# Moving the 64-row decode tile from the last tile group to the first, with the setup staging for the relative bias and sub-keys relocated

A Trainium2 kernel in raw Bass, reviewed for correctness before it was run.

## The reference

~~~python
import jax
import jax.numpy as jnp
from jax import lax
import numpy as np
D_MODEL = 1024
BATCH = 1
SEQ = 1024
DEPTH = 1
DEC_BATCH = 1
DEC_SEQ = 64
PAST_LEN = 1024
CHUNK = 64
N_PAST_CHUNKS = 8
ATTN_REACH = N_PAST_CHUNKS * CHUNK
BAND = (N_PAST_CHUNKS + 1) * CHUNK
N_HEADS_A = 8
HEAD_DIM_A = 64
D_ATTN = N_HEADS_A * HEAD_DIM_A
REL_CLIP = 256
N_REL = 2 * REL_CLIP + 1
ATTN_SCALE = HEAD_DIM_A ** -0.5
N_HEADS_B = 4
DK_B = 128
DV_B = 128
D_RNN = N_HEADS_B * DK_B
IN_WIDTHS = (D_ATTN, D_ATTN, D_ATTN, D_RNN, D_RNN, D_RNN, D_RNN, D_MODEL, D_MODEL)
D_IN = sum(IN_WIDTHS)
IN_SPLITS = tuple(sum(IN_WIDTHS[:i + 1]) for i in range(len(IN_WIDTHS) - 1))
PEER_HEADS = 8
N_KEYS = 128
N_EXPERTS = N_KEYS * N_KEYS
PEER_HALF = 128
PEER_TOPK = 16
PEER_BLOCK = 128
EPS = 1e-6
kernel_name = 'streaming_hybrid_bandattn_hgrn2_peer'
def rmsnorm(x, gain):
    xf = x.astype(jnp.float32)
    y = xf * lax.rsqrt(jnp.mean(xf * xf, axis=-1, keepdims=True) + EPS)
    return (y * gain.astype(jnp.float32)).astype(x.dtype)
def mixer_proj(x, norm_g, w_in, lb):
    b, t, _ = x.shape
    z = rmsnorm(x, norm_g) @ w_in
    q_a, k_a, v_a, f_b, i_b, q_b, g_b, gate_a, gate_b = jnp.split(z, IN_SPLITS, axis=-1)
    def heads_a(a):
        return a.reshape(b, t, N_HEADS_A, HEAD_DIM_A)
    def heads_b(a):
        return a.reshape(b, t, N_HEADS_B, -1).transpose(0, 2, 1, 3).astype(jnp.float32)
    lbh = lb.reshape(N_HEADS_B, 1, DK_B)
    fg = lbh + (1.0 - lbh) * jax.nn.sigmoid(heads_b(f_b))
    logf = jnp.log(fg)
    k_b = 1.0 - fg
    qb = jax.nn.silu(heads_b(q_b))
    vb = heads_b(i_b)
    return heads_a(q_a), heads_a(k_a), heads_a(v_a), qb, k_b, vb, logf, g_b, gate_a, gate_b
def band_attention_prompt(q, k, v, rel_bias):
    b, s, h, d = q.shape
    nc = s // CHUNK
    qc = q.reshape(b, nc, CHUNK, h, d)
    pad = ((0, 0), (ATTN_REACH, 0), (0, 0), (0, 0))
    kc = jnp.pad(k, pad).reshape(b, nc + N_PAST_CHUNKS, CHUNK, h, d)
    vc = jnp.pad(v, pad).reshape(b, nc + N_PAST_CHUNKS, CHUNK, h, d)
    kb = jnp.concatenate([kc[:, i:i + nc] for i in range(N_PAST_CHUNKS + 1)], axis=2)
    vb = jnp.concatenate([vc[:, i:i + nc] for i in range(N_PAST_CHUNKS + 1)], axis=2)
    t_idx = jnp.arange(CHUNK)[:, None]
    j_idx = jnp.arange(BAND)[None, :]
    dist = ATTN_REACH + t_idx - j_idx
    bias = rel_bias[:, jnp.clip(dist, -REL_CLIP, REL_CLIP) + REL_CLIP].astype(jnp.float32)
    key_pos = (jnp.arange(nc)[:, None] - N_PAST_CHUNKS) * CHUNK + j_idx
    scores = jnp.einsum('bnthd,bnjhd->bnhtj', qc, kb).astype(jnp.float32) * ATTN_SCALE + bias
    scores = jnp.where((key_pos >= 0)[None, :, None, None, :], scores, -jnp.inf)
    p = jax.nn.softmax(scores, axis=-1).astype(v.dtype)
    return jnp.einsum('bnhtj,bnjhd->bnthd', p, vb).reshape(b, s, h, d)
def band_attention_step(q, k_new, v_new, k_cache, v_cache, rel_bias):
    past = k_cache.shape[1]
    t = q.shape[1]
    keys = jnp.concatenate([k_cache.astype(k_new.dtype), k_new], axis=1)
    vals = jnp.concatenate([v_cache.astype(v_new.dtype), v_new], axis=1)
    dist = past + jnp.arange(t)[:, None] - jnp.arange(past + t)[None, :]
    bias = rel_bias[:, jnp.clip(dist, -REL_CLIP, REL_CLIP) + REL_CLIP].astype(jnp.float32)
    scores = jnp.einsum('bthd,bjhd->bhtj', q, keys).astype(jnp.float32) * ATTN_SCALE + bias
    p = jax.nn.softmax(scores, axis=-1).astype(vals.dtype)
    return jnp.einsum('bhtj,bjhd->bthd', p, vals)
def hgrn2_chunk(s0, q, k, v, logf):
    t = q.shape[2]
    cum = jnp.cumsum(logf, axis=2)
    causal = jnp.arange(t)[:, None] >= jnp.arange(t)[None, :]
    decay = jnp.exp(jnp.where(causal[..., None], cum[:, :, :, None, :] - cum[:, :, None, :, :], -jnp.inf))
    attn = jnp.einsum('bhtk,bhsk,bhtsk->bhts', q, k, decay)
    o = jnp.einsum('bhtk,bhkv->bhtv', q * jnp.exp(cum), s0) + jnp.einsum('bhts,bhsv->bhtv', attn, v)
    last = cum[:, :, -1:, :]
    s_new = jnp.exp(last[:, :, 0, :])[..., None] * s0 + jnp.einsum('bhsk,bhsv->bhkv', k * jnp.exp(last - cum), v)
    return s_new, o
def hgrn2_prompt(q, k, v, logf):
    b, h, s, _ = q.shape
    nc = s // CHUNK
    def to_chunks(a):
        return a.reshape(b, h, nc, CHUNK, a.shape[-1]).transpose(2, 0, 1, 3, 4)
    s0 = jnp.zeros((b, h, DK_B, DV_B), jnp.float32)
    def step(state, inp):
        return hgrn2_chunk(state, *inp)
    s_fin, o = lax.scan(step, s0, (to_chunks(q), to_chunks(k), to_chunks(v), to_chunks(logf)))
    return s_fin, o.transpose(1, 2, 0, 3, 4).reshape(b, h, s, DV_B)
def peer(x, w_query, sub_keys, u_tab, v_tab):
    shp = x.shape
    xt = x.reshape(-1, D_MODEL)
    n = xt.shape[0]
    q = (xt @ w_query).reshape(n, PEER_HEADS, 2, PEER_HALF)
    s = jnp.einsum('nhpd,phkd->nhpk', q, sub_keys).astype(jnp.float32)
    sv, si = lax.top_k(s, PEER_TOPK)
    comb = (sv[:, :, 0, :, None] + sv[:, :, 1, None, :]).reshape(n, PEER_HEADS, PEER_TOPK * PEER_TOPK)
    cv, ci = lax.top_k(comb, PEER_TOPK)
    i1 = jnp.take_along_axis(si[:, :, 0], ci // PEER_TOPK, axis=-1)
    i2 = jnp.take_along_axis(si[:, :, 1], ci % PEER_TOPK, axis=-1)
    idx = i1 * N_KEYS + i2
    gate = jax.nn.softmax(cv, axis=-1)
    pad = (-n) % PEER_BLOCK
    nb = (n + pad) // PEER_BLOCK
    xt_p = jnp.pad(xt, ((0, pad), (0, 0))).reshape(nb, PEER_BLOCK, D_MODEL)
    idx_p = jnp.pad(idx, ((0, pad), (0, 0), (0, 0))).reshape(nb, PEER_BLOCK, PEER_HEADS, PEER_TOPK)
    gate_p = jnp.pad(gate, ((0, pad), (0, 0), (0, 0))).reshape(nb, PEER_BLOCK, PEER_HEADS, PEER_TOPK)
    def block(args):
        xb, ib, gb = args
        hid = jax.nn.gelu(jnp.einsum('nd,nhkd->nhk', xb, u_tab[ib]).astype(jnp.float32), approximate=False)
        return jnp.einsum('nhk,nhkd->nd', (gb * hid).astype(v_tab.dtype), v_tab[ib])
    out = lax.map(block, (xt_p, idx_p, gate_p))
    return out.reshape(-1, D_MODEL)[:n].reshape(shp).astype(x.dtype)
def finish_layer(x, o_a, o_b, g_b, gate_a, gate_b, hgrn_g, w_a, w_b, w_out,
                 norm_ffn, w_query, sub_keys, u_tab, v_tab):
    b, t, _ = x.shape
    oa = o_a.reshape(b, t, D_ATTN)
    ob = o_b.transpose(0, 2, 1, 3)
    ob = ob * lax.rsqrt(jnp.mean(ob * ob, axis=-1, keepdims=True) + EPS) * hgrn_g.astype(jnp.float32)
    ob = ob * jax.nn.silu(g_b.reshape(b, t, N_HEADS_B, DV_B).astype(jnp.float32))
    ob = ob.reshape(b, t, D_RNN).astype(x.dtype)
    merged = jax.nn.sigmoid(gate_a) * (oa @ w_a) + jax.nn.sigmoid(gate_b) * (ob @ w_b)
    h = x + merged @ w_out
    return h + peer(rmsnorm(h, norm_ffn), w_query, sub_keys, u_tab, v_tab)
def setup_inputs(seed: int = 0) -> dict:
    key = jax.random.key(seed)
    ks = jax.random.split(key, 20)
    def nrm(k, shape, scale):
        return jax.random.normal(k, shape, jnp.float32) * scale
    a_len = min(ATTN_REACH, PAST_LEN)
    return {
        'x_prompt': nrm(ks[0], (BATCH, SEQ, D_MODEL), 1.0),
        'x_sample': nrm(ks[1], (DEC_BATCH, DEC_SEQ, D_MODEL), 1.0),
        'cache_attn_k': nrm(ks[2], (DEPTH, DEC_BATCH, a_len, N_HEADS_A, HEAD_DIM_A), 1.0),
        'cache_attn_v': nrm(ks[3], (DEPTH, DEC_BATCH, a_len, N_HEADS_A, HEAD_DIM_A), 1.0),
        'state_hgrn': nrm(ks[4], (DEPTH, DEC_BATCH, N_HEADS_B, DK_B, DV_B), 0.5),
        'norm_mix': 1.0 + nrm(ks[5], (DEPTH, D_MODEL), 0.05),
        'w_in': nrm(ks[6], (DEPTH, D_MODEL, D_IN), D_MODEL ** -0.5),
        'rel_bias': nrm(ks[7], (DEPTH, N_HEADS_A, N_REL), 0.2),
        'lb_logits': nrm(ks[8], (DEPTH + 1, D_RNN), 0.1),
        'hgrn_norm': 1.0 + nrm(ks[9], (DEPTH, N_HEADS_B, DV_B), 0.05),
        'w_branch_a': nrm(ks[10], (DEPTH, D_ATTN, D_MODEL), D_ATTN ** -0.5),
        'w_branch_b': nrm(ks[11], (DEPTH, D_RNN, D_MODEL), D_RNN ** -0.5),
        'w_out': nrm(ks[12], (DEPTH, D_MODEL, D_MODEL), D_MODEL ** -0.5),
        'norm_ffn': 1.0 + nrm(ks[13], (DEPTH, D_MODEL), 0.05),
        'peer_query': nrm(ks[14], (DEPTH, D_MODEL, PEER_HEADS * 2 * PEER_HALF), D_MODEL ** -0.5),
        'peer_subkeys': nrm(ks[15], (DEPTH, 2, PEER_HEADS, N_KEYS, PEER_HALF), PEER_HALF ** -0.5),
        'peer_u': nrm(ks[16], (DEPTH, N_EXPERTS, D_MODEL), D_MODEL ** -0.5),
        'peer_v': nrm(ks[17], (DEPTH, N_EXPERTS, D_MODEL), PEER_HEADS ** -0.5),
        'norm_final': 1.0 + nrm(ks[18], (D_MODEL,), 0.05),
    }
def reference(x_prompt, x_sample, cache_attn_k, cache_attn_v, state_hgrn, norm_mix, w_in, rel_bias,
              lb_logits, hgrn_norm, w_branch_a, w_branch_b, w_out, norm_ffn, peer_query, peer_subkeys,
              peer_u, peer_v, norm_final):
    lb_all = jnp.cumsum(jax.nn.softmax(lb_logits.astype(jnp.float32), axis=0), axis=0)
    xp = x_prompt
    xs = x_sample
    keep = min(ATTN_REACH, x_prompt.shape[1])
    kp_rows, vp_rows, sp_states = [], [], []
    ks_rows, vs_rows, ss_states = [], [], []
    for l in range(DEPTH):
        lb = lb_all[l]
        qa, ka, va, qb, kb, vb, logf, gb, ga_gate, gb_gate = mixer_proj(xp, norm_mix[l], w_in[l], lb)
        oa = band_attention_prompt(qa, ka, va, rel_bias[l])
        s_fin, ob = hgrn2_prompt(qb, kb, vb, logf)
        kp_rows.append(ka[:, ka.shape[1] - keep:])
        vp_rows.append(va[:, va.shape[1] - keep:])
        sp_states.append(s_fin.astype(x_prompt.dtype))
        xp = finish_layer(xp, oa, ob, gb, ga_gate, gb_gate, hgrn_norm[l], w_branch_a[l], w_branch_b[l],
                          w_out[l], norm_ffn[l], peer_query[l], peer_subkeys[l], peer_u[l], peer_v[l])
        qa, ka, va, qb, kb, vb, logf, gb, ga_gate, gb_gate = mixer_proj(xs, norm_mix[l], w_in[l], lb)
        oa = band_attention_step(qa, ka, va, cache_attn_k[l], cache_attn_v[l], rel_bias[l])
        s_new, ob = hgrn2_chunk(state_hgrn[l].astype(jnp.float32), qb, kb, vb, logf)
        ks_rows.append(ka)
        vs_rows.append(va)
        ss_states.append(s_new.astype(x_sample.dtype))
        xs = finish_layer(xs, oa, ob, gb, ga_gate, gb_gate, hgrn_norm[l], w_branch_a[l], w_branch_b[l],
                          w_out[l], norm_ffn[l], peer_query[l], peer_subkeys[l], peer_u[l], peer_v[l])
    y_prompt = rmsnorm(xp, norm_final)
    y_sample = rmsnorm(xs, norm_final)
    new_k_prompt = jnp.stack(kp_rows, axis=0)
    new_v_prompt = jnp.stack(vp_rows, axis=0)
    new_state_prompt = jnp.stack(sp_states, axis=0)
    new_k_sample = jnp.stack(ks_rows, axis=0)
    new_v_sample = jnp.stack(vs_rows, axis=0)
    new_state_sample = jnp.stack(ss_states, axis=0)
    return (y_prompt, y_sample, new_k_prompt, new_v_prompt, new_state_prompt, new_k_sample, new_v_sample, new_state_sample)
_drawn_inputs = setup_inputs
def setup_inputs(seed=0):
    import zlib
    import numpy as np
    out = dict(_drawn_inputs(seed))
    spreads = {}
    factors = {'rel_bias': 3.104}
    for name, (base, spread) in spreads.items():
        noise = np.random.default_rng([zlib.crc32(name.encode()), seed]).standard_normal(out[name].shape)
        drawn = base * np.exp(spread * noise) if base else spread * noise
        out[name] = jnp.asarray(drawn.astype(out[name].dtype))
    for name, factor in factors.items():
        out[name] = (out[name] * factor).astype(out[name].dtype)
    return out
~~~

## The kernel before

This version passed the check below.

Parts that the change does not touch are left out, as marked.

~~~python
from contextlib import ExitStack
import concourse.bass as bass
from concourse import mybir
F32 = mybir.dt.float32
U32 = mybir.dt.uint32
ALU = mybir.AluOpType
ACT = mybir.ActivationFunctionType
AX = mybir.AxisListType.X
P = 128
D = 1024
DK = D // P
SEQ = 1024
DEC = 64
CH = 64
HA = 8
DA = 512
CB = DA // P
HB = 4
EPS = 1e-6
NREL = 513
CLIP = 256
REACH = 512
WIN = 640
SCALE = 64 ** -0.5
NEG = -1e30
LOWEST = -3.0e38
NEXP = 16384
PH = 8
TOPK = 16
NL = 6
LEVELS = [32, 16, 8, 4, 2, 1]
SAMPLE = 8
GROUPS = [[(0, 128, 0)], [(1, 128, 0), (2, 128, 128)], [(3, 128, 0), (4, 128, 128)],
          [(5, 128, 0), (6, 128, 128)], [(SAMPLE, 64, 0), (7, 128, 64)]]
NG = len(GROUPS)
NT = sum(len(g) for g in GROUPS)
WG = 256
MOST = max(len(g) for g in GROUPS)
SG = [g for g in range(NG) if any(t[0] == SAMPLE for t in GROUPS[g])][0]
KV = 6
NW = 3
R = 14
ND = 6
LISTS = 4
ALL_ON_PE = "IF"
NONE_ON_PE = ""
def width(g):
    return sum(t[1] for t in GROUPS[g])
def heads_in(tid):
    return PH // 2 if tid == SAMPLE else PH
TILES = [t for g in GROUPS for t in g]
HEAD = [(tn, h) for tn, t in enumerate(TILES) for h in range(heads_in(t[0]))]
FIRST = [HEAD.index((tn, 0)) for tn in range(NT)]
HEADS = len(HEAD)
def last_head(q):
    return q + 1 == HEADS or HEAD[q + 1][1] == 0
def tiles_to(g):
    return sum(len(t) for t in GROUPS[:g])
def slices(g):
    nt = len(GROUPS[g])
    nh = sum(heads_in(t[0]) for t in GROUPS[g])
    a = [6.0, 2.5, 0.5, 1.5, 0.5, 3.0] + [2.0] * nt
    b = [1.7] * (8 + 2 * nt) + [2.0]
    c = [1.8] * (2 * (HA * nt + 3))
    d = [1.5] + [1.3] * 16 + [0.5]
    e = [1.7] * (8 + 4 * nt) + [0.5]
    f = ([2.5, 2.5, 3.0, 4.5, 2.0] + [2.3, 1.5, 1.2, 2.0] * HB + [1.0, 0.5, 2.0, 1.5]) * nt
    gg = [1.3] * 16 + [0.5]
    h = [1.7] * (4 * nt) + [0.5, 2.5, 0.5, 1.5, 3.0] + [1.5] * nt
    before = [(s, x) for s, costs in zip("ABCDEFGHI", (a, b, c, d, e, f, gg, h, [4.0])) for x in costs]
    return before + [("I", 1.5)] * (6 * nh), len(before) + 6
def units():
    out = []
    ended = {}
    for m in range(HEADS + 2):
        now = []
        for k in range(TOPK):
            now.append(("R", m, k))
            if k == 2 and 1 <= m <= HEADS:
                now.append(("G", m - 1, 0))
            if k == 9 and 1 <= m <= HEADS:
                now.append(("W", m - 1, 0))
        if m >= 2 and last_head(m - 2):
            now.append(("S", HEAD[m - 2][0], 0))
            ended[HEAD[m - 2][0]] = m
        for tn, last in ended.items():
            if m - last < 3:
                now.append(("F", tn, m - last))
        out.append(now)
    out.append([("F", NT - 1, 1), ("F", NT - 1, 2)])
    return out
def order():
    work = units()
    for stage, _ in slices(0)[0][:slices(0)[1]]:
        yield 0, stage, None
    m = 0
    for g in range(NG):
        todo = [(g, stage, c) for stage, c in slices(g)[0][slices(g)[1]:]]
        if g + 1 < NG:
            todo += [(g + 1, stage, c) for stage, c in slices(g + 1)[0][:slices(g + 1)[1]]]
        last = m + sum(heads_in(t[0]) for t in GROUPS[g])
        items = [it for now in work[m:last] for it in now]
        total = sum(c for _, _, c in todo) * (1 if g + 1 < NG else 2.5)
        spent = at = 0
        for n, it in enumerate(items):
            while at < len(todo) and spent <= total * n / len(items):
                yield todo[at][0], todo[at][1], None
                spent += todo[at][2]
                at += 1
            yield None, None, it
        for q, stage, _ in todo[at:]:
            yield q, stage, None
        m = last
    for now in work[m:]:
        for it in now:
            yield None, None, it
def split_rows():
    out = [[] for _ in range(HEADS)]
    stage = ""
    left = len(slices(NG - 1)[0])
    for g, s, it in order():
        if it is None:
            stage = s
            left -= g == NG - 1
        elif it[0] == "R" and it[1] >= 2:
            every = stage in ALL_ON_PE and left > 0
            if every or (it[2] % 2 and (stage not in NONE_ON_PE or left == 0)):
                out[it[1] - 2].append(it[2])
    return out
ON_PE = split_rows()
def row_table():
    rows, taken = [], {}
    count = {"dve": 0, "pe": 0}
    for m in range(HEADS + 2):
        for k in range(TOPK):
            for kind, q in (("u", m if m < HEADS else None), ("v", m - 2 if m >= 2 else None)):
                if q is None:
                    continue
                who = "pe" if kind == "v" and k in ON_PE[q] else "dve"
                taken[kind, q, k] = (len(rows), who, count[who])
                count[who] += 1
                rows.append((m, kind, q, k))
    return rows, taken
def weights_at():
    pe = [(q + 2, k) for q in range(HEADS) for k in ON_PE[q]]
    out = {}
    for n, (m, k) in enumerate(pe):
        out.setdefault(max(pe[max(0, n - 4)], (m - 1, 10)), []).append((m - 2, k))
    return out
def interleave(mix, unit):
    steps = {}
    for g, _, it in order():
        if it is None:
            if g not in steps:
                steps[g] = mix(g)
            next(steps[g])
        else:
            unit(*it)
    for left in steps.values():
        for _ in left:
            raise AssertionError("slices are left")
def plan_projections():
    blocks, products = [], []
    def add(g, stage, w, nk, c0, nc_, kind, what):
        b = len(blocks)
        blocks.append((w, nk, c0, nc_))
        if kind == "fm":
            for s in range(nc_ // P):
                products.append((g, stage, b, "fm", what, c0 // P + s, s, None))
        else:
            for ti in range(len(GROUPS[g])):
                products.append((g, stage, b, "tm", what, c0, 0, ti))
    for g in range(len(GROUPS)):
        for c in (0, 256):
            add(g, "B", "w_in", 8, c, 256, "fm", "q")
        for c in (512, 768):
            add(g, "B", "w_in", 8, c, 256, "fm", "k")
        for c in (1024, 1280):
            add(g, "B", "w_in", 8, c, 256, "tm", "v")
        for i in range(4):
            add(g, "D", "w_in", 8, 3584 + 256 * i, 256, "fm", "gate")
            if i % 2:
                add(g, "D", "w_a", 4, 512 * (i // 2), 512, "fm", "branch")
        for c in (1536, 1792):
# ... lines 185 to 188 left out
            add(g, "E", "w_in", 8, c, 256, "tm", "i")
        for c in (3072, 3328):
            add(g, "E", "w_in", 8, c, 256, "tm", "g")
        for i in range(4):
            add(g, "G", "w_in", 8, 4608 + 256 * i, 256, "fm", "gate")
            if i % 2:
                add(g, "G", "w_b", 4, 512 * (i // 2), 512, "fm", "branch")
        for i in range(4):
            add(g, "H", "w_out", 8, 256 * i, 256, "tm", "o")
        half = heads_in(GROUPS[g][0][0])
        for i in range(half):
            for h in range(i, PH, half):
                add(g, "I", "w_query", 8, 256 * h, 256, "fm", "query")
    return blocks, products
def build(nc, x_prompt, x_sample, cache_k, cache_v, state_in, norm_mix, w_in, rel_bias, lb_logits,
          hgrn_norm, w_a, w_b, w_out, norm_ffn, w_query, sub_keys, u_tab, v_tab, norm_final,
          y_prompt, y_sample, k_prompt, v_prompt, state_prompt, k_sample, v_sample, state_sample):
    weights = {"w_in": w_in[0], "w_a": w_a[0], "w_b": w_b[0], "w_out": w_out[0], "w_query": w_query[0]}
    xp, xs = x_prompt[0], x_sample[0]
    blocks, products = plan_projections()
    last_product = {}
    for n, pr in enumerate(products):
        last_product[pr[2]] = n
    by_stage = {}
    for n, pr in enumerate(products):
        by_stage.setdefault((pr[0], pr[1]), []).append(n)
    att = [(g, h, ti) for g in range(NG) for h in range(HA) for ti in range(len(GROUPS[g]))]
    att_no = {s: n for n, s in enumerate(att)}
    tile_no = {(g, ti): n for n, (g, ti) in enumerate((g, ti) for g in range(NG) for ti in range(len(GROUPS[g])))}
    norm_no = {}
    for g in range(NG):
        for s in "AH":
            for ti in range(len(GROUPS[g])):
                norm_no[g, s, ti] = len(norm_no)
    norm_batch = {(g, s): 2 * g + n for g in range(NG) for n, s in enumerate("AH")}
    top_no = {}
    for g in range(NG):
        for ti in range(len(GROUPS[g])):
            for h in range(heads_in(GROUPS[g][ti][0])):
                top_no[g, ti, h] = len(top_no)
    rows_in, taken = row_table()
    diag_at = weights_at()
    made_to = [sum(len(ON_PE[p]) for p in range(q + 1)) for q in range(HEADS)]
    pe_of = [[taken["v", q, k][2] for q in range(HEADS) if HEAD[q][0] == tn for k in ON_PE[q]] for tn in range(NT)]
    h_scr = nc.dram_tensor("h_scr", (SEQ + DEC, D), F32, kind="Internal").ap()
    rel_line = nc.dram_tensor("rel_line", (HA, 768), F32, kind="Internal").ap()
    rel_scr = nc.dram_tensor("rel_scr", (HA, P, WIN), F32, kind="Internal").ap()
    sk_scr = nc.dram_tensor("sk_scr", (P, 16 * P), F32, kind="Internal").ap()
    xn_scr = nc.dram_tensor("xn_scr", (SEQ + DEC, D), F32, kind="Internal").ap()
    def rows_of(ap_prompt, ap_sample, tid):
        return ap_sample if tid == SAMPLE else ap_prompt[tid * P:(tid + 1) * P, :]
    with ExitStack() as ctx:
        def sb(name, shape, dt=F32):
            return ctx.enter_context(nc.sbuf_tensor(name, shape, dt))
        def sem(name):
            return ctx.enter_context(nc.semaphore(name))
        PS = ctx.enter_context(nc.psum_tensor("PS", [P, 8, 512], F32))
        masks = sb("masks", [P, NL + 1, P])
        ident = masks[:, NL, :]
        sel = sb("sel", [P, DEC])
        gain_mix = sb("gain_mix", [P, DK])
        lbl = sb("lbl", [P, 2, HB])
        lb = sb("lb", [P, HB])
        one_lb = sb("one_lb", [P, HB])
        iota16 = sb("iota16", [P, TOPK])
        restart = sb("restart", [P, WG])
        xnT = sb("xnT", [P, DK, WG])
        kT = sb("kT", [P, CB, KV * P])
        v = sb("v", [P, KV, DA])
        T12 = sb("T12", [P, 2, MOST, DA])
        T1 = T12[:, 0]
        T2 = T12[:, 1]
        skT = T12[:, :, :, :].rearrange("p a b c -> p (a b c)")[:, 0:2048]
        wring = sb("wring", [P, NW, 2048])
        S_tile = sb("S_tile", [P, HB, 2, P])
        S_mid = sb("S_mid", [P, HB, P])
        ss = sb("ss", [P, 8])
        rstd = sb("rstd", [P, 8])
        idx = sb("idx", [P, LISTS * P], U32)
        gates = sb("gates", [P, LISTS * P])
        arena = sb("arena", [P, 20 * WG + 7680])
        ring = sb("ring", [P, R, D])
        xt = sb("xt", [P, 2, D])
        acc = sb("acc", [P, 2, D])
        diag = sb("diag", [P, ND, P])
        hid = sb("hid", [P, 2, TOPK])
        glu = sb("glu", [P, 2, TOPK])
        wk = sb("wk", [P, 2, TOPK])
        esum = sb("esum", [P, 2])
        erstd = sb("erstd", [P, 2])
        def cut(ap, *shape):
            names = "abcd"[:len(shape)]
            if len(shape) == 1:
                return ap
            return ap.rearrange(f"p ({' '.join(names)}) -> p {' '.join(names)}", **dict(zip(names, shape)))
        def part(at, *shape):
            n = 1
            for k in shape:
                n *= k
            return cut(arena[:, 20 * WG + at:20 * WG + at + n], *shape)
        M = cut(arena[:, 0:8 * WG], DK, WG)
        Q = cut(arena[:, 8 * WG:12 * WG], CB, WG)
        K2 = cut(arena[:, 12 * WG:16 * WG], CB, WG)
        Q2 = cut(arena[:, 16 * WG:20 * WG], CB, WG)
        kC = cut(arena[:, 0:2048], CB, 4 * P)
        vC = cut(arena[:, 12 * WG:12 * WG + 2048], 4, DA)
        kS = sb("kS", [P, CB, DEC])
        vS = sb("vS", [P, DA])
        hx = part(2 * D, 2, D)
        xn = part(4 * D, 2, D)
        gain_ffn = part(6 * D, D)
        kc = part(0, 4, DA)
        bias = part(6144, 2, WIN)
        gain_hgrn = part(5120, DA)
        sc = part(0, 2, WIN)
        pt = part(2 * WIN, 2, WIN)
        nmax = part(4 * WIN, 4)
        rsum = part(4 * WIN + 4, 4)
        rinv = part(4 * WIN + 8, 4)
        sg = part(0, DK, WG)
        E = part(0, NL + 1, HB, P)
        Lq = part(3584, NL, P)
        Lk = part(4352, NL, P)
        Am = part(5120, NL + 1, P)
        attnT = part(6016, 2, P)
        ecum = part(6272, HB, P)
        kdT = part(6784, P)
        ob = part(6912, HB, P)
        ssq = part(7424, HB)
        rsq = part(7428, HB)
        elast = part(7432, HB, 2)
        junk = part(7440, P)
        qp = part(0, 2 * PH, WG)
        s1 = part(5120, 2, 2, P)
        s2 = part(5888, 2, P)
        comb = part(6144, TOPK, TOPK)
        comb2 = part(6400, TOPK * TOPK)
        eq = part(6656, 2, TOPK, TOPK)
        sv = part(7168, 2, TOPK)
        sif = part(7200, 2, TOPK)
        cv = part(7232, TOPK)
        abf = part(7248, 2, TOPK)
        i12 = part(7280, 2, TOPK)
        ge = part(7312, TOPK)
        gsum = part(7328, 1)
        ginv = part(7329, 1)
        ncv = part(7330, 1)
        si = part(7336, 2, TOPK).bitcast(U32)
        ci = part(7368, TOPK).bitcast(U32)
        ab = part(7384, 2, TOPK).bitcast(U32)
        rel = arena[0:HA, 12 * WG:12 * WG + 767]
        sk = cut(arena[:, 0:2048], 16, P)
        skTs = part(3072, 16, P)
        const_in, rel_in, sk_in, relE, rel_out, sk_tr, sk_cp, sk_out, consts, lb_d, lb_a, state_loaded = [
            sem(n) for n in ("const_in", "rel_in", "sk_in", "relE", "rel_out", "sk_tr", "sk_cp", "sk_out",
                             "consts", "lb_d", "lb_a", "state_loaded")]
        dve_chain = sem("dve_chain")
        merged = sem("merged")
        w_in_sem = [sem(f"w_landed{n}") for n in range(NW)]
        pj_ready = sem("pj_ready")
        pj_free = [sem("pj_free0"), sem("pj_free1")]
        x_in, n_sq, n_ms, n_rt, n_rs, xn_ready, tr_ready = [sem(n) for n in (
            "x_in", "n_sq", "n_ms", "n_rt", "n_rs", "xn_ready", "tr_ready")]
        tr_free = sem("tr_free")
        kc_in, vc_in, kt_tr, kt_cp, kv_out = [sem(n) for n in ("kc_in", "vc_in", "kt_tr", "kt_cp", "kv_out")]
        bias_in = [sem("bias_in0"), sem("bias_in1")]
        at_sc, at_biased, at_max, at_exp, at_pT, at_ptc, at_pv, at_rinv, at_oa = [sem(n) for n in (
            "at_sc", "at_biased", "at_max", "at_exp", "at_pT", "at_ptc", "at_pv", "at_rinv", "at_oa")]
        oT_tr, oT_cp = sem("oT_tr"), sem("oT_cp")
        f_fg, f_ln = sem("f_fg"), sem("f_ln")
        hg_D, hg_E, hg_kq, hg_L, hg_at, hg_red, hg_kdT, hg_kdc, hg_st, hg_S, hg_o, hg_oc, hg_ms, hg_rt, hg_ob, \
            hg_oT, hg_obc, st_out = [sem(n) for n in (
                "hg_D", "hg_E", "hg_kq", "hg_L", "hg_at", "hg_red", "hg_kdT", "hg_kdc", "hg_st", "hg_S", "hg_o",
                "hg_oc", "hg_ms", "hg_rt", "hg_ob", "hg_oT", "hg_obc", "st_out")]
        h_out = sem("h_out")
        skT_in, tk_sc, tk_cp, tk_done, tk_cv, tk_exp = [sem(n) for n in (
            "skT_in", "tk_sc", "tk_cp", "tk_done", "tk_cv", "tk_exp")]
        gain_in, gf_in, rel_mid, gh_in, acc_clear, folded = [sem(n) for n in (
            "gain_in", "gf_in", "rel_mid", "gh_in", "acc_clear", "folded")]
        xt_in = [sem("xt_in0"), sem("xt_in1")]
        row_in = [sem(f"row_in{r}") for r in range(R)]
        dve_used, pe_used = sem("dve_used"), sem("pe_used")
        diag_made, v_added = sem("diag_made"), sem("v_added")
        e_gelu, e_w, e_sq, e_ms, e_rt, e_y, y_out, e_rs = [sem(n) for n in (
            "e_gelu", "e_w", "e_sq", "e_ms", "e_rt", "e_y", "y_out", "e_rs")]
        block = ctx.enter_context(nc.Block())
        def n_tr(g, s, ti):
            return 2 * norm_no[g, s, ti]
        def geometry(g, ti):
            tid, rows, _ = GROUPS[g][ti]
            return rows, (REACH + DEC if tid == SAMPLE else P * (min(tid, 4) + 1))
        def gate_product(g, s, c):
            return [n for n in by_stage[g, s] if products[n][4] == "gate" and (products[n][5] - 28) % 8 == c][0]
        tile_rows = [rows for _, rows, _ in TILES]
        tile_ids = [tid for tid, _, _ in TILES]
        stn = tile_ids.index(SAMPLE)
        s_slot = (tile_ids[stn + 1] + 1) % 2
        xt_landed = [sum(48 if tile_ids[t] == SAMPLE else 32 for t in range(tn % 2, tn + 1, 2)) for tn in range(NT)]
        def list_at(q):
            tn, h = HEAD[q]
            return tn % LISTS * P + h * TOPK
        tile_at = [(g, ti) for g in range(NG) for ti in range(len(GROUPS[g]))]
        k_tiles = {g: [ti for ti, (tid, _, _) in enumerate(GROUPS[g]) if tid >= 4] for g in range(NG)}
        kt_before = {g: sum(len(k_tiles[q]) for q in range(g)) for g in range(NG + 1)}
        x_tiles = {(g, s): 16 * (2 * tiles_to(g) + (2 if s == "H" else 1) * len(GROUPS[g]))
                   for g in range(NG) for s in "AH"}
        @block.sync
        def _(sp):
            for ti, (tid, rows, _) in enumerate(GROUPS[0]):
                sp.dma_start(hx[0:rows, ti, :], rows_of(xp, xs, tid)).then_inc(x_in, 16)
            def load_weights(b):
                w, nk, c0, n = blocks[b]
                if b >= NW:
                    sp.wait_ge(pj_ready, last_product[b - NW] + 1)
                sp.dma_start(wring[:, b % NW, 0:nk * n].rearrange("p (k n) -> p k n", k=nk),
                             weights[w].rearrange("(k p) n -> p k n", p=P)[:, :, c0:c0 + n])\
                  .then_inc(w_in_sem[b % NW], 16)
            for b in range(len(blocks)):
                load_weights(b)
                if b == NW - 1:
                    sp.dma_start(sk, sub_keys[0].rearrange("a h k d -> k (a h) d")).then_inc(sk_in, 16)
            sp.wait_ge(hg_S, HB * 9)
            sp.dma_start(state_prompt[0, 0].rearrange("h k v -> k h v"), S_tile[:, :, (tile_ids[-1] + 1) % 2, :]).then_inc(st_out, 16)
            sp.wait_ge(kv_out, 32 * 5)
            sp.wait_ge(st_out, 32)
            sp.wait_ge(y_out, 16 * 9)
        @block.gpsimd
        def _(pool):
            pool.memset(ident, 0.0).then_inc(consts, 1)
            pool.wait_ge(consts, 1)
            pool.affine_select(out=ident, in_=ident, compare_op=ALU.not_equal, fill=1.0, base=0,
                               pattern=[[-1, P]], channel_multiplier=1).then_inc(consts, 1)
            pool.iota(iota16[:, :], pattern=[[1, TOPK]], base=0, channel_multiplier=0,
                      allow_small_or_imprecise_dtypes=True).then_inc(consts, 1)
            pool.memset(masks[:, 0:NL, :], 0.0).then_inc(consts, 1)
            pool.wait_ge(consts, 4)
            for lev, s in enumerate(LEVELS):
                pool.memset(masks[:, lev, :].rearrange("p (b t s) -> p b t s", t=2, s=s)[:, :, 1, :], 1.0)\
                    .then_inc(consts, 1)
            pool.wait_ge(relE, 1)
            pool.dma_start(rel_line[:, 0:767], rel[:, 0:767]).then_inc(rel_mid, 16)
            pool.wait_ge(rel_mid, 16)
            pool.dma_start(rel_scr, bass.AP(rel_line.tensor, 127, [[768, HA], [-1, P], [1, WIN]])).then_inc(rel_out, 16)
            pool.wait_ge(consts, 10)
            for lev, s in enumerate(LEVELS):
                m = masks[:, lev, :].rearrange("p (b w) -> p b w", w=2 * s)
                nb = P // (2 * s)
                pool.affine_select(out=m, in_=m, compare_op=ALU.is_ge, fill=0.0, base=0,
                                   pattern=[[-2 * s, nb], [0, 2 * s]], channel_multiplier=1).then_inc(consts, 1)
            pool.wait_ge(consts, 16)
            for lev, s in enumerate(LEVELS):
                m = masks[:, lev, :].rearrange("p (b w) -> p b w", w=2 * s)
                nb = P // (2 * s)
                pool.affine_select(out=m, in_=m, compare_op=ALU.is_ge, fill=0.0, base=s - 1,
                                   pattern=[[2 * s, nb], [0, 2 * s]], channel_multiplier=-1).then_inc(consts, 1)
            def load_tile(tn):
                g, ti = tile_at[tn]
                tid, rows, _ = GROUPS[g][ti]
                pool.wait_ge(h_out, 32 * tiles_to(g + 1))
                if tn >= 2:
                    pool.wait_ge(y_out, 16 * (tn - 1))
                pool.dma_start(xt[0:rows, tn % 2, :], xn_scr[tid * P:tid * P + rows, :]).then_inc(xt_in[tn % 2], 16)
                if tid == SAMPLE:
                    pool.dma_start(xt[DEC:P, tn % 2, :], xn_scr[tid * P:tid * P + rows, :]).then_inc(xt_in[tn % 2], 16)
                    pool.memset(acc[DEC:P, tn % 2, :], 0.0).then_inc(acc_clear, 1)
                pool.dma_start(acc[0:rows, tn % 2, :], h_scr[tid * P:tid * P + rows, :]).then_inc(xt_in[tn % 2], 16)
            for n, (m, kind, q, k) in enumerate(rows_in):
                tn, h = HEAD[q]
                g, ti = tile_at[tn]
                if kind == "u" and k == 0:
                    if h == 0:
                        load_tile(tn)
                    pool.wait_ge(tk_done, top_no[g, ti, h] + 1)
                if n >= R:
                    _, who, seq = taken[rows_in[n - R][1:]]
                    pool.wait_ge(dve_used if who == "dve" else pe_used, seq + 1)
                at = list_at(q) + k
                pool.indirect_dma_start(
                    ring[:, n % R, :], None, u_tab if kind == "u" else v_tab,
                    bass.IndirectOffsetOnAxis(ap=idx[:, at:at + 1], axis=0)).then_inc(row_in[n % R], 16)
        @block.tensor
        def _(pe):
            def product(n, act_in):
                g, _, b, kind, what, _, s, ti = products[n]
                _, nk, _, ncol = blocks[b]
                w = wring[:, b % NW, 0:nk * ncol].rearrange("p (k n) -> p k n", k=nk)
                pe.wait_ge(w_in_sem[b % NW], 16 * (b // NW + 1))
                if n >= 2:
                    pe.wait_ge(pj_free[n % 2], n // 2)
                for k in range(nk):
                    if kind == "fm":
                        W = width(g)
                        mm = pe.matmul(PS[:, n % 2, 0:W], w[:, k, s * P:(s + 1) * P], act_in[:, k, 0:W],
                                       start=(k == 0), stop=(k == nk - 1))
                    else:
                        _, rows, c0 = GROUPS[g][ti]
                        mm = pe.matmul(PS[0:rows, n % 2, 0:ncol], act_in[:, k, c0:c0 + rows], w[:, k, :],
                                       start=(k == 0), stop=(k == nk - 1))
                mm.then_inc(pj_ready, 1)
            def turn_rows(g, s, ti):
                tid, rows, c0 = GROUPS[g][ti]
                pe.wait_ge(xn_ready, norm_no[g, s, ti] + 1)
# ... lines 491 to 500 left out
            def mix(g):
                tiles = GROUPS[g]
                nt = len(tiles)
                W = width(g)
# ... lines 505 to 515 left out
                kt = kt_before[g]
                turns = [(kS if tiles[ti][0] == SAMPLE else kT[:, :, tiles[ti][0] % KV * P:(tiles[ti][0] % KV + 1) * P],
                          tiles[ti][1]) for ti in k_tiles[g]]
                for i, (src, rows) in enumerate(turns):
# ... lines 520 to 532 left out
                if g == 0:
                    pe.wait_ge(sk_in, 16)
                    for b in range(4):
                        for k in range(4):
                            mm = pe.transpose(PS[:, 2 + b, k * P:(k + 1) * P], sk[:, 4 * b + k, :], ident[:, :])
                        mm.then_inc(sk_tr, 1)
                yield
# ... lines 540 to 546 left out
                def keys_of(ti):
                    tid, rows, _ = tiles[ti]
                    if tid == SAMPLE:
                        return [(kC[:, :, t * P:(t + 1) * P], vC[:, t, :], P) for t in range(4)] + [
                            (kS, vS, DEC)]
# ... lines 552 to 614 left out
                for ti, (tid, rows, c0) in enumerate(tiles):
                    ft = tile_no[g, ti]
                    nch = rows // CH
                    for _ in range(4):
                        yield
                    if tid == SAMPLE:
                        pe.wait_ge(state_loaded, 16)
                    yield
# ... lines 623 to 631 left out
                    def outputs(h):
# ... lines 633 to 637 left out
                        pe.matmul(PS[0:rows, 4, 0:P], attnT[0:rows, fh % 2, 0:rows], T1[0:rows, ti, h * P:(h + 1) * P],
                                  start=True, stop=True, skip_group_check=True)
                        s_in = S_tile[:, h, s_slot if tid == SAMPLE else tid % 2, :]
                        for c in range(nch):
                            mm = pe.matmul(PS[c * CH:(c + 1) * CH, 4, 0:P], ecum[:, h, c * CH:(c + 1) * CH],
# ... lines 643 to 700 left out
                def key_scores(i):
# ... lines 702 to 707 left out
                    if o >= 2:
                        pe.wait_ge(tk_cp, o - 1)
                    for r0, hh in ((0, h), (DEC, h + PH // 2)) if tid == SAMPLE else ((0, h),):
                        for p in range(2):
                            mm = pe.matmul(PS[r0:r0 + rows, 2 + o % 2, p * P:(p + 1) * P], qp[:, 2 * hh + p, c0:c0 + rows],
# ... lines 713 to 727 left out
            def unit(kind, m, k):
                if kind == "S" and m == stn:
                    pe.wait_ge(dve_used, 1 + max(taken["v", q, k_][2] for q in range(FIRST[m], FIRST[m] + heads_in(SAMPLE))
                                                 for k_ in range(TOPK) if k_ not in ON_PE[q]))
                    for half in range(2):
# ... lines 733 to 745 left out
                for half in range(2):
                    mm = pe.matmul(PS[0:rows, 6 + half, :], diag[:, seq % ND, 0:rows],
                                   ring[:, n % R, 512 * half:512 * (half + 1)],
                                   start=(seq == pe_of[tn][0]), stop=(seq == pe_of[tn][-1] and tn != stn),
                                   skip_group_check=True)
# ... lines 751 to 753 left out
        def _(act):
            with nc.allow_non_contiguous_dma(reason="small vectors laid over partitions"):
                act.dma_start(gain_mix[:, :], norm_mix[0].rearrange("(k p) -> p k", p=P)).then_inc(const_in, 16)
                act.dma_start(lbl[:, :, :], lb_logits.rearrange("a (h p) -> p a h", p=P)).then_inc(const_in, 16)
                act.dma_start(rel[:, 383:767], bass.AP(rel_bias.tensor, NREL - 1, [[NREL, HA], [-1, 384]]))\
                   .then_inc(rel_in, 16)
            act.wait_ge(consts, 2)
# ... lines 761 to 765 left out
            def load_bias(g, h):
                bh = g * HA + h
                if bh >= 2:
                    q = att_no[((bh - 2) // HA, (bh - 2) % HA, len(GROUPS[(bh - 2) // HA]) - 1)]
                    act.wait_ge(at_biased, q + 1)
                for t0, j0 in ((0, 0), (64, 64)):
# ... lines 772 to 788 left out
            def mix(g):
                tiles = GROUPS[g]
                nt = len(tiles)
                W = width(g)
# ... lines 793 to 826 left out
                for i_, n in enumerate(by_stage[g, "B"]):
# ... lines 828 to 831 left out
                    elif what == "k":
                        c -= 4
                        for tid, rows, c0 in tiles:
                            t0 = tid % KV * P
                            dst = kS[:, c, 0:DEC] if tid == SAMPLE else kT[:, c, t0:t0 + P]
                            i = act.activation(dst, PS[:, n % 2, c0:c0 + rows], ACT.Copy)
                    else:
                        tid, rows, _ = tiles[ti]
                        dst = vS if tid == SAMPLE else v[:, tid % KV, :]
                        i = act.activation(dst[0:rows, c - 1024:c - 768], PS[0:rows, n % 2, 0:256], ACT.Copy)
                    i.then_inc(pj_free[n % 2], 1)
# ... lines 843 to 857 left out
                for ti in k_tiles[g]:
                    tid, rows, _ = tiles[ti]
                    ko = k_sample[0, 0] if tid == SAMPLE else k_prompt[0, 0, (tid - 4) * P:(tid - 3) * P]
                    vo = v_sample[0, 0] if tid == SAMPLE else v_prompt[0, 0, (tid - 4) * P:(tid - 3) * P]
                    act.dma_start(ko.rearrange("t h d -> t (h d)"), T2[0:rows, ti, :]).then_inc(kv_out, 16)
                    vt = vS[0:rows, :] if tid == SAMPLE else v[:, tid % KV, :]
                    act.dma_start(vo.rearrange("t h d -> t (h d)"), vt).then_inc(kv_out, 16)
                act.dma_start(gain_hgrn, bass.AP(hgrn_norm.tensor, 0, [[0, P], [1, DA]])).then_inc(gh_in, 16)
# ... lines 866 to 910 left out
                for k in range(n + 3):
                    if 1 <= k <= n:
                        exps(steps[k - 1])
                        _, h, ti = steps[k - 1]
                        if ti == nt - 1 and h + 2 < HA:
                            load_bias(g, h + 2)
                    yield
# ... lines 918 to 952 left out
                for ti, (tid, rows, c0) in enumerate(tiles):
# ... lines 954 to 987 left out
                    outputs(HB - 1)
                    if tid == SAMPLE:
                        act.wait_ge(hg_S, HB * (stn + 1))
                        act.dma_start(state_sample[0, 0].rearrange("h k v -> k h v"), S_mid[:, :, :]).then_inc(st_out, 16)
# ... lines 992 to 1094 left out
        def _(dve):
# ... lines 1096 to 1140 left out
            def mix(g):
                tiles = GROUPS[g]
                W = width(g)
# ... lines 1144 to 1157 left out
                if g == 0:
                    dve.wait_ge(rel_in, 16)
                    dve.tensor_copy(rel[:, 0:383], rel[:, 383:384].to_broadcast([HA, 383])).then_inc(relE, 1)
                for _ in range(8 + 2 * nt):
                    yield
                yield
                def bias_max(step):
                    i = att_no[step]
                    _, h, ti = step
                    rows, w = geometry(g, ti)
                    bh = g * HA + h
                    dve.wait_ge(at_sc, i + 1)
                    dve.wait_ge(bias_in[bh % 2], 32 * (bh // 2 + 1))
# ... lines 1171 to 1231 left out
                for ti, (tid, rows, c0) in enumerate(tiles):
# ... lines 1233 to 1258 left out
                    for h in range(HB):
# ... lines 1260 to 1283 left out
                        if ft == stn + 1:
                            dve.wait_ge(st_out, 16)
                        s_in = S_tile[:, h, s_slot if tid == SAMPLE else tid % 2, :]
                        i = dve.scalar_tensor_tensor(out=S_mid[:, h, :], in0=s_in, scalar=elast[:, h, 0:1],
                                                     in1=PS[:, 5, P:2 * P], op0=ALU.mult, op1=ALU.add)
# ... lines 1289 to 1390 left out
            def unit(kind, m, k):
# ... lines 1392 to 1397 left out
                elif kind == "R":
                    if m < HEADS:
# ... lines 1400 to 1406 left out
                        dve.wait_ge(row_in[n % R], 16 * (n // R + 1))
                        row = ring[:, n % R, :]
                        dve.tensor_tensor_reduce(row, row, xt[:, s, :], 1.0, 0.0, ALU.mult, ALU.add,
                                                 hid[:, m % 2, k:k + 1]).then_inc(dve_used, 1)
                    if m >= 2 and k not in ON_PE[m - 2]:
# ... lines 1412 to 1418 left out
                        dve.wait_ge(dve_used, latest[0])
                        dve.scalar_tensor_tensor(out=acc[:, s, :], in0=ring[:, n % R, :],
                                                 scalar=wk[:, q % 2, k:k + 1], in1=acc[:, s, :],
                                                 op0=ALU.mult, op1=ALU.add).then_inc(dve_used, 1)
# ... lines 1423 to 1448 left out
_INS = ["x_prompt", "x_sample", "cache_attn_k", "cache_attn_v", "state_hgrn", "norm_mix", "w_in", "rel_bias",
        "lb_logits", "hgrn_norm", "w_branch_a", "w_branch_b", "w_out", "norm_ffn", "peer_query", "peer_subkeys",
        "peer_u", "peer_v", "norm_final"]
_FLAT = {"peer_u": 1, "peer_v": 1}
_OUTS = [(1, SEQ, D), (1, DEC, D), (1, 1, 512, HA, 64), (1, 1, 512, HA, 64), (1, 1, HB, P, P),
         (1, 1, DEC, HA, 64), (1, 1, DEC, HA, 64), (1, 1, HB, P, P)]
def kernel(**inputs):
    import numpy as _np
# ... lines 1457 to 1461 left out
    for name in _INS:
# ... lines 1463 to 1466 left out
        args.append(nc.dram_tensor(f"in_{name}", a.shape, _mybir.dt.from_np(a.dtype), kind="ExternalInput").ap())
    for i, shape in enumerate(_OUTS):
        args.append(nc.dram_tensor(f"out_{i}", shape, _mybir.dt.float32, kind="ExternalOutput").ap())
# ... lines 1470 to 1474 left out
~~~

## The change

The decode tile now shares the first group with prompt tile 0, and the last group holds only prompt tile 7. This changes which work sits in the pipeline's prologue and which in its tail. The cached keys and values of the decode tile are now needed in group 0, where they occupy the arena ranges that `rel` and `sk` used for setup staging. Those two buffers therefore move into ring slots 0 to 2, which are idle until the first expert row is gathered.

~~~diff
--- before.py
+++ after.py
@@ -29,10 +29,10 @@
 TOPK = 16
 NL = 6
 LEVELS = [32, 16, 8, 4, 2, 1]
 SAMPLE = 8
-GROUPS = [[(0, 128, 0)], [(1, 128, 0), (2, 128, 128)], [(3, 128, 0), (4, 128, 128)],
-          [(5, 128, 0), (6, 128, 128)], [(SAMPLE, 64, 0), (7, 128, 64)]]
+GROUPS = [[(SAMPLE, 64, 0), (0, 128, 64)], [(1, 128, 0), (2, 128, 128)], [(3, 128, 0), (4, 128, 128)],
+          [(5, 128, 0), (6, 128, 128)], [(7, 128, 0)]]
 NG = len(GROUPS)
 NT = sum(len(g) for g in GROUPS)
 WG = 256
 MOST = max(len(g) for g in GROUPS)
@@ -335,10 +335,10 @@
         ncv = part(7330, 1)
         si = part(7336, 2, TOPK).bitcast(U32)
         ci = part(7368, TOPK).bitcast(U32)
         ab = part(7384, 2, TOPK).bitcast(U32)
-        rel = arena[0:HA, 12 * WG:12 * WG + 767]
-        sk = cut(arena[:, 0:2048], 16, P)
+        rel = ring[0:HA, 2, 0:767]
+        sk = cut(ring[:, 0:2, :].rearrange("p a b -> p (a b)"), 16, P)
         skTs = part(3072, 16, P)
         const_in, rel_in, sk_in, relE, rel_out, sk_tr, sk_cp, sk_out, consts, lb_d, lb_a, state_loaded = [
             sem(n) for n in ("const_in", "rel_in", "sk_in", "relE", "rel_out", "sk_tr", "sk_cp", "sk_out",
                              "consts", "lb_d", "lb_a", "state_loaded")]
~~~

## The check

The check is the build for the chip, then a run in the instruction-level simulator with its race detector on. The run must end, and the outputs must be finite and agree with the reference within bounds. The ways it can end:

A. it passes
B. a data race: two accesses to the same memory (SBUF, PSUM or DRAM) that nothing orders, a PSUM bank conflict among them
C. a semaphore race: a wait that different increments can meet, or an increment or clear that is not ordered with a wait and can change what the wait sees
D. deadlock or hang: instructions wait on each other for ever, whether the build finds the cycle, the simulator stops, or the run times out
E. NaN or inf turns up in an output or on the way
F. wrong values: finite, but they differ from the reference by more than the check allows
G. a read of memory that was never written or still holds another tile's data, or an access out of bounds
H. the build refuses the kernel: no space, an operand or instruction that the hardware rules do not allow, or a check of the builder such as low-precision accumulation
I. the chip stops the program with an error

## The review, before the run

Most of the bookkeeping follows from `GROUPS`. The question is which code relied on group 0 having no cache and no output keys, or on the decode group being last.

**Staging moved to the ring (safe).**
- `sk` fills ring slots 0 and 1. SP writes it, and PE reads it after `pe.wait_ge(sk_in, 16)`.
- The first gather into slot 0 waits for `tk_done`. That should lie behind `sk_tr`, `sk_cp`, `sk_out`, `skT_in` and `tk_sc`.
- `rel` in slot 2 is read by a Pool DMA, and Pool waits for `rel_mid` before any gather.
- The old places did collide: `kC` covers `arena[:, 0:2048]`, and `vC` begins at `12 * WG`. The move is necessary.

**Arena in group 0 (safe).**
- `hx[:, 1]` is part 3072..4096 and `xn[:, 0]` is 4096..5120. Both lie under `skTs` (3072..5120).
- The `skTs` copies follow `sk_tr`, which PE issues after transposing `xn`. The earlier readers are therefore ordered.
- `kc` (0..2048) touches neither.

**Recurrent state (visible part safe).**
- `s_slot` becomes (0+1)%2 = 1. Tile 0 reads slot 0 and writes slot 1 after the decode tile, the same pattern as before with the slots exchanged.
- `if ft == stn + 1: dve.wait_ge(st_out, 16)` protects `S_mid`.
- The final state is still in slot 0.
- A start-up memset covering both slots would need ordering against the state load. That line is not shown.

**PEER counts (safe).**
- `xt_landed[0]` is 48, matching three DMAs of 16.
- `HEADS` stays 68, and `y_out` still totals 144.
- `kv_out` still has five tiles of two DMAs.
- Query block order follows `heads_in(GROUPS[g][0][0])`.

**PSUM banks 2..5 at the end of stage B in group 0 (least trusted).**
- Before, `k_tiles[0]` was empty because tile 0 is below 4, and the cache was handled in group 4. The sub-key transposes were then the only work in this slot.
- Now `k_tiles[0] = [0]`, since the decode tile has id 8. PE first transposes `kS`. The four `kc` blocks that become `kC` must also be turned in this group.
- These need banks from 2..5, because 0 and 1 hold projections (`PS[:, n % 2, ...]`) and 6 and 7 belong to the expert rows.
- PE then runs `if g == 0:` with only `pe.wait_ge(sk_in, 16)`, and writes `PS[:, 2 + b, k * P:(k + 1) * P]` for all four banks.
- `sk_in` orders the SP load of `sk`. It says nothing about `kt_cp`, which reports that the previous transposes were evacuated.
- Unless the omitted lines just above end in a full `kt_cp` wait, PE overwrites a bank whose K data is still being copied. The natural place for that wait is later, before the attention scores.
- The Trainium skill's PSUM page says TensorE writing a bank and quadrant while another engine reads it is a collision, not an arbitration.

**`kt_tr` and `kt_cp` counts.**
- `kt_before` sums only `len(k_tiles[q])`. No separate semaphore exists for cache transposes, so they very likely share this pair.
- With the decode group last, the four extra increments came after every other use.
- Now group 0 would end at 1 + 4 = 5, while `kt_before[2]` is 1. A wait for turn 2 in group 2 is already met, and the copy may read before its transpose.
- This is a second unordered PSUM access. It comes later in the run than the sub-key one.

**Other ways to fail.**
- A hang would follow if the evacuating engine handled `sk_tr` before both the `kS` turn and the cache turns, or if cache waits were based on `kt_before[NG]`.
- A hidden `g - 1` lookup in a dict such as `kt_before` under `g == SG` would stop the build.
- Neither is visible, and both are less likely than the missing bank wait.
- Numerics are unchanged.

Chances: A 16%, B 56%, C 4%, D 12%, E 1%, F 4%, G 2%, H 4%, I 1%.

Forecast: B

## The result

The version failed with a data race.

~~~text
PsumBankConflict: PSUM bank conflict (core 0): PE WRITE(PS) and the earlier Activation READ(PS) both use PSUM bank 3, partitions 0-31, and nothing orders them: the earlier instruction is Activation instruction #46 and engine PE is only synchronized with Activation instructions through #45. Two engines may not access one 2048-byte PSUM bank within the same 32-partition quadrant at the same time, reads included and whether or not their bytes overlap (here partitions 0-127 on Activation and 0-127 on PE): the bank is one single-ported RAM per partition and the hardware does not arbitrate. On trn2 the NEFF runs to completion and NRT reports TRAINIUM_NC_ERROR_TYPE_PSUM_COLLISION (NRT_EXEC_COMPLETED_WITH_ERR, code 1004), a colliding read can return corrupted data and a colliding Activation or DVE write is mostly dropped; measured for every pairing of a PE write, an Activation read or write and a DVE read or write in one block, clean across quadrants and across banks. Order the two with a semaphore wait, or put them on different banks. (neuron-cc's scheduler fences such pairs, in a pass concourse does not run; Tile serializes the accesses to each PSUM bank.)
Prior Instruction I-18908 : ACT Activation wait:S[kt_tr]>=2 out=[dt.float32@arena_set:[[12800, 128], [512, 4], [1, 128]]] in=[dt.float32@PS_set+1536:[[4096, 128], [1, 512]], 0, 1, 0] func=ActivationFunctionType.Copy  update:S[kt_cp]++1
Current Instruction I-9434 :  PE Matmult out=[dt.float32@PS_set+1536:[[4096, 128], [1, 128]]] in=[dt.float32@masks_set+768:[[896, 128], [1, 128]], dt.float32@ring_set+512:[[14336, 128], [1, 128]]] start_tensor_calc=True stop_tensor_calc=True is_transpose=True tile_size=(128, 128) tile_position=(0, 0) 
~~~

## The repair

A later version passed the same check. Against the failing version:

~~~diff
--- before.py
+++ after.py
@@ -383,19 +383,19 @@
         tile_ids = [tid for tid, _, _ in TILES]
         stn = tile_ids.index(SAMPLE)
         s_slot = (tile_ids[stn + 1] + 1) % 2
         xt_landed = [sum(48 if tile_ids[t] == SAMPLE else 32 for t in range(tn % 2, tn + 1, 2)) for tn in range(NT)]
         def list_at(q):
             tn, h = HEAD[q]
             return tn % LISTS * P + h * TOPK
         tile_at = [(g, ti) for g in range(NG) for ti in range(len(GROUPS[g]))]
         k_tiles = {g: [ti for ti, (tid, _, _) in enumerate(GROUPS[g]) if tid >= 4] for g in range(NG)}
-        kt_before = {g: sum(len(k_tiles[q]) for q in range(g)) for g in range(NG + 1)}
+        kt_before = {g: sum(len(k_tiles[q]) for q in range(g)) + (4 if g > SG else 0) for g in range(NG + 1)}
         x_tiles = {(g, s): 16 * (2 * tiles_to(g) + (2 if s == "H" else 1) * len(GROUPS[g]))
                    for g in range(NG) for s in "AH"}
         @block.sync
         def _(sp):
             for ti, (tid, rows, _) in enumerate(GROUPS[0]):
                 sp.dma_start(hx[0:rows, ti, :], rows_of(xp, xs, tid)).then_inc(x_in, 16)
             def load_weights(b):
                 w, nk, c0, n = blocks[b]
                 if b >= NW:
@@ -525,18 +525,19 @@
                     for t in range(4):
                         i = len(turns) + t
                         if i >= 4:
                             pe.wait_ge(kt_cp, kt + i - 3)
                         for c in range(CB):
                             mm = pe.transpose(PS[:, 2 + i % 4, c * P:(c + 1) * P], kc[:, t, c * P:(c + 1) * P],
                                               ident[:, :])
                         mm.then_inc(kt_tr, 1)
                 if g == 0:
+                    pe.wait_ge(kt_cp, len(k_tiles[g]) + 4)
                     pe.wait_ge(sk_in, 16)
                     for b in range(4):
                         for k in range(4):
                             mm = pe.transpose(PS[:, 2 + b, k * P:(k + 1) * P], sk[:, 4 * b + k, :], ident[:, :])
                         mm.then_inc(sk_tr, 1)
                 yield
                 if k_tiles[g]:
                     pe.wait_ge(kt_cp, kt + len(k_tiles[g]) + (4 if g == SG else 0))
                 if g == 0:
~~~

## Which parts matter

Each of these was run through the same check:

- only the part of the repair at lines 392 to 392 (from `kt_before = {g: sum(len(k_tiles[q]) for q in range(g)) for g in range(`) of the failing version: failed with a data race, as before
- only the part of the repair at lines 534 to 534 (from `pe.wait_ge(sk_in, 16)`) of the failing version: failed with a data race ("RaceCondition: Single-core race (core 0) / READ(T12) without proper synchronization with prior op WRITE(T12) which is Activation instruction #759, but this READ is only synchronized with Activation instructions through #755. The current op is SDMA packets on HWDGE queue of Activation (qActDynamicHW) engines 0,1,2,3,4,5,6,7,8,9,10,11,12,13,14,15 (#72 on engine 0). / Prior Instruction I-20369 : ACT Activation wait:S[kt_tr]>=2 out=[dt.float32@T12_set+1536:[[2048, 128], [1, 512]]] in=[dt.float32@PS_set+1024:[[4096, 128], [1, 512]], 0, 1, 0] func=ActivationFu")

## Why

**Cause.** The edit to `GROUPS` puts the decode tile in group 0, so `SG` is now 0. Two pieces of code relied on the cache being turned in the last group. The tool reported the first. A later run exposed the second.

**The reported conflict.** In group 0, `k_tiles[0]` is now `[0]`, so there is one turn (`kS`, i = 0), followed by the four cached blocks (i = 1 to 4). Each goes to `PS[:, 2 + i % 4, ...]`, that is banks 2, 3, 4, 5 and 2 again.

The only wait in that loop is `pe.wait_ge(kt_cp, kt + i - 3)` under `if i >= 4`. With kt = 0 it is reached once, at i = 4, and asks for `kt_cp` ≥ 1. That covers only the copy of turn 0.

PE then enters `if g == 0:`, waits for `sk_in`, and transposes sub-keys into `PS[:, 2 + b, ...]` for b = 0 to 3. The full wait, `pe.wait_ge(kt_cp, kt + len(k_tiles[g]) + (4 if g == SG else 0))`, comes only after that block and its `yield`.

The message fits these numbers:
- The Activation copy waits for `kt_tr` ≥ 2, reads `PS_set+1536` (bank 3) and writes the start of the arena. That is cached block 0 going into `kC`, i = 1.
- The PE write is at `PS_set+1536` with source `ring_set+512`. That is sub-key block 4, so b = 1, k = 0.
- PE is synchronized through Activation #45 and the copy is #46. This fits #45 being turn 0's copy, the only one waited for.

Banks 4 and 5, and bank 2 with i = 4, lack the wait in the same way. No message names them.

Before the change the two never met. `k_tiles[0]` was empty, and the cache was turned in group 4, where `if g == 0:` is false.

**The second fault.** The four cache turns also raise `kt_tr` and `kt_cp`, but `kt_before` counted only `k_tiles`. With the decode group last, nothing followed them.

Now group 0 ends at 1 + 4 = 5, while `kt_before[2]` is 1. Group 2's one turn (tile 4, ti = 1) therefore has the target 2, which is already met.

The run with only the new wait shows this. A copy with `kt_tr` ≥ 2 writes `T12_set+1536`, which is `T2[:, 1]`. A DMA on the Activation queue reads `T12` without waiting for that write.

**The repair.** `pe.wait_ge(kt_cp, len(k_tiles[g]) + 4)` before the sub-key block asks for 1 + 4 = 5, which is every copy of group 0. It is a real cure: PE cannot write sub-keys into banks 2 to 5 until all five turns have been evacuated.

Adding `(4 if g > SG else 0)` makes `kt_before` 0, 5, 5, 6, 8, 9, which matches the true counts at the start of each group and after the last. Group 2's copy then waits for 6.

Both parts are needed. The `kt_before` line alone fails as before, and the wait alone fails with the `T12` race. The repair leaves the moves of `rel` and `sk` into the ring as they are, so they were not the fault.

**Not settled.** The Activation side's waits around the copies and the output DMA are among the lines left out, so the exact wait that let the DMA go early is inferred from the counts. Whether banks 2, 4 and 5, or groups 3 and 4, would also have been reported was not run.

## On a chip

It could do harm on a chip. The Trainium skill's PSUM page states that a TensorE write meeting a ScalarE read in one bank and quadrant raises an error with status 1004 and can corrupt the read, and by the code a late copy would also put sub-key data into `kC`. The second race could likewise send stale `T2` rows to the new-key output; that rests on the code and the second tool message.

## The review in hindsight

The review was right on the letter and on the place. The deciding step was to recompute `k_tiles[0]` as `[0]`, and to notice that `if g == 0:` is guarded only by `pe.wait_ge(sk_in, 16)` while writing all of banks 2 to 5. It also guessed correctly that the full `kt_cp` wait sits later, before the scores.

Its second suspicion, 5 increments against `kt_before[2]` = 1, was the second half of the repair, and its order of appearance was right too. In detail it named the copy reading PSUM before its transpose, which the short count also allows but neither message reports. What the run reported was the output DMA reading `T2` with nothing ordering it after the copy, a consequence of the same short count that the review did not follow downstream. Its phrase "turn 2 in group 2" is also loose: group 2 has one turn, and 2 is that turn's target value.

## What to carry to other kernels

When work moves to another trip of an unrolled loop, list every block guarded by a fixed trip (`g == 0`, `g == SG`) and check which of them now run in the same trip on the same PSUM banks. A wait on the load of an operand does not order the destination bank unless it also covers the evacuation; PE needs a wait that covers the evacuation of whatever it last put there. Recompute each running base of a shared semaphore such as `kt_before` with all its increments, since extra increments that were harmless in the last trip can let later waits counted from that base pass early.
